# A change to a kernel

A Trainium2 kernel in Tile for eight cores. Each change is traced through the code before it is run; then its result is given, and at the end why.

## The inputs

From the reference program:

~~~python
D_MODEL = 1024
BATCH = 1
SEQ = 512
DEPTH = 1
CHUNK = 64
MIX_WIDTH = D_MODEL
ATTN_WIDTH = MIX_WIDTH // 2
ATTN_HEAD_DIM = 64
ATTN_HEADS = ATTN_WIDTH // ATTN_HEAD_DIM
ATTN_KV_HEADS = max(1, ATTN_HEADS // 4)
ATTN_GROUP = ATTN_HEADS // ATTN_KV_HEADS
WINDOW = 128
WIN_CHUNKS = WINDOW // CHUNK
DN_WIDTH = MIX_WIDTH - ATTN_WIDTH
DN_HEAD_DIM = 128
DN_HEADS = DN_WIDTH // DN_HEAD_DIM
DN_CONV_WIDTH = 4
N_EXPERTS = 32
TOP_K = 4
D_FF = D_MODEL
SWIGLU_LIMIT = 7.0
SWIGLU_ALPHA = 1.702
MOE_BLOCK = 128
NORM_EPS = 1e-6
IN_SIZES = (ATTN_HEADS * ATTN_HEAD_DIM, ATTN_KV_HEADS * ATTN_HEAD_DIM, ATTN_KV_HEADS * ATTN_HEAD_DIM,
            DN_WIDTH, DN_WIDTH, DN_WIDTH, DN_WIDTH, DN_HEADS, DN_HEADS)
IN_WIDTH = sum(IN_SIZES)
IN_SPLITS = tuple(int(s) for s in np.cumsum(IN_SIZES)[:-1])
kernel_name = "hybrid_swa_sink_gdn_moe_block"
~~~

The reference program's inputs, by name, type and shape, before any split over the cores:

~~~text
x: bfloat16 [1, 512, 1024]
norm_mix_w: bfloat16 [1, 1024]
w_in: bfloat16 [1, 1024, 2824]
attn_q_norm_w: bfloat16 [1, 64]
attn_k_norm_w: bfloat16 [1, 64]
attn_sinks: bfloat16 [1, 8]
dn_conv_w: bfloat16 [1, 4, 1536]
dn_a_log: bfloat16 [1, 4]
dn_dt_bias: bfloat16 [1, 4]
dn_out_norm_w: bfloat16 [1, 128]
w_out: bfloat16 [1, 1024, 1024]
norm_ffn_w: bfloat16 [1, 1024]
router_w: bfloat16 [1, 1024, 32]
router_b: bfloat16 [1, 32]
expert_w_gate_up: bfloat16 [1, 32, 1024, 2048]
expert_b_gate_up: bfloat16 [1, 32, 2048]
expert_w_down: bfloat16 [1, 32, 1024, 1024]
expert_b_down: bfloat16 [1, 32, 1024]
~~~

## The kernel

This version passes the check below. Parts that the changes do not touch are left out, as marked.

~~~python
from concourse import mybir, bass
BF = mybir.dt.bfloat16
F = mybir.dt.float32
I32 = mybir.dt.int32
A = mybir.AluOpType
AF = mybir.ActivationFunctionType
X = mybir.AxisListType.X
E8 = ("core_a", "core_b", "hbm")
RG = [list(range(8))]
EPS = 1e-6
C = 128
def input_shard_spec():
    return {
        "expert_w_gate_up": (None, E8, None, None),
        "expert_w_down": (None, E8, None, None),
        "expert_b_gate_up": (None, E8, None),
    }
class Arena:
    def __init__(self, pool, limit):
        self.pool, self.limit, self.held, self.names = pool, limit, [], {}
    def __call__(self, name, shape, dtype, s, e):
        if name in self.names:
            return self.pool.tile(shape, dtype, name=name, tag=name, offset=self.names[name])
        n = 1
        for d in shape[1:]:
            n *= d
        size = -(-n * mybir.dt.size(dtype) // 32) * 32
        self.place(name, size, s, e)
        return self.pool.tile(shape, dtype, name=name, tag=name, offset=self.names[name])
    def place(self, name, size, s, e):
        off = 0
        for o, z, s2, e2 in sorted(self.held):
            if s2 <= e and s <= e2 and o < off + size and off < o + z:
                off = o + z
        assert off + size <= self.limit, (name, off, size, [(q, sum(h[1] for h in self.held if h[2] <= q <= h[3])) for q in range(s, e + 1)])
        self.held.append((off, size, s, e))
        self.names[name] = off
def kernel(tc, ins, outs):
    nc = tc.nc
    V, S, G, T, P = nc.vector, nc.scalar, nc.gpsimd, nc.tensor, nc.sync
# ... lines 41 to 44 left out
    E = mybir.EngineType
    SYNC = mybir.DependencyInfo(mybir.DependencyClass.Sync, mybir.DependencyReason.DATA)
    def merge(gens, until=None):
        while gens:
            for g in list(gens):
                try:
                    next(g)
                except StopIteration:
                    gens.remove(g)
                    if g is until:
                        return
    with tc.sbuf_pool(name="sb", bufs=1) as pool, tc.psum_pool(name="pp", bufs=8) as pp:
        al = Arena(pool, 207 * 1024)
        def ps(dt=F):
            return pp.tile([128, 512] if dt == F else [128, 1024], dt, name="ps", tag="ps")
        spans = {"w00": (0, 60), "w01": (0, 60), "w10": (0, 60), "w11": (0, 52), "w20": (0, 52),
                 "w21": (30, 52), "w02": (30, 60), "w12": (30, 60), "w22": (30, 60)}
        for nm, (s0, e0) in spans.items():
            al.place(nm, 16384, s0, e0)
        for nm, kb, s0 in (
            [("acc", 8, 40), ("S1", 4, 40), ("Sg", 4, 40)]
            + [("y%d_" % e, 2, 40) for e in range(4)]
            + [("sgt%d" % e, 1, 40) for e in range(4)]
            + [("xe0", 2, 40), ("xe1", 2, 40), ("act0", 2, 50), ("act1", 2, 50), ("act2", 2, 50), ("act3", 2, 50), ("ga0", 2, 50), ("ga1", 2, 50), ("eex", 2, 50), ("up", 2, 50)]
        ):
            al.place(nm, kb * 1024, s0, 60)
        x = ins["x"]
        x_sb = al("x_sb", [128, 4, 1024], BF, 0, 10)
        W = al("W", [128, 8, 648], BF, 0, 10)
# ... lines 74 to 85 left out
        rb = al("rb", [64, 32], BF, 0, 39)
        bdn = al("bdn", [32, 1024], BF, 0, 45)
        bcol = al("bcol", [128, 8, 8], BF, 0, 39)
        xo = al("xo", [64, 1024], BF, 0, 39)
# ... lines 90 to 93 left out
        S.dma_start(out=wmix[:], in_=ins["norm_mix_w"][0].rearrange("(p k) -> p k", k=8))
        hd = ap_ // 2
        hf = ap_ % 2
        S.dma_start(out=cw[:, 0:128], in_=cwv[:, bass.ds(hd * 128 + 512, 128)])
        S.dma_start(out=cw[:, 128:256], in_=cwv[:, bass.ds(hd * 128, 128)])
        S.dma_start(out=cw[:, 256:320], in_=cwv[:, bass.ds(hd * 128 + hf * 64 + 1024, 64)])
        S.dma_start(out=cw[:, 320:384], in_=cwv[:, bass.ds(hd * 128 + (1 - hf) * 64 + 1024, 64)])
        hd = sp // 2
        hf = sp % 2
        for t in range(4):
            P.dma_start(out=x_sb[:, t, :], in_=x[0, 128 * t : 128 * (t + 1), :])
            if t == 3:
                P.dma_start(out=W[:, :, 264:392], in_=wv[:, :, bass.ds(hd * 128 + 1280, 128)])
        P.dma_start(out=W[:, :, 392:520], in_=wv[:, :, bass.ds(hd * 128 + 768, 128)])
        P.dma_start(out=W[:, :, 520:584], in_=wv[:, :, bass.ds(hd * 128 + hf * 64 + 1792, 64)])
        P.dma_start(out=W[:, :, 584:648], in_=wv[:, :, bass.ds(hd * 128 + (1 - hf) * 64 + 1792, 64)])
        P.dma_start(out=W[:, :, 0:64], in_=wv[:, :, bass.ds(sp * 64, 64)])
        P.dma_start(out=W[:, :, 64:128], in_=wv[:, :, bass.ds((sp // 4) * 64 + 512, 64)])
        P.dma_start(out=W[:, :, 256:264], in_=wv[:, :, 2816:2824])
        P.dma_start(out=W[:, :, 128:192], in_=wv[:, :, bass.ds((sp // 4) * 64 + 640, 64)])
        P.dma_start(out=W[:, :, 192:256], in_=wv[:, :, bass.ds(hd * 128 + hf * 64 + 2304, 64)])
        P.dma_start(out=par[:, 0:1], in_=ins["dn_a_log"][0, bass.ds(hd, 1)].partition_broadcast(128))
        P.dma_start(out=par[:, 1:2], in_=ins["dn_dt_bias"][0, bass.ds(hd, 1)].partition_broadcast(128))
        P.dma_start(out=wqk2[:, 0:1], in_=ins["attn_q_norm_w"][0].unsqueeze(1))
        P.dma_start(out=wqk2[:, 1:2], in_=ins["attn_k_norm_w"][0].unsqueeze(1))
        P.dma_start(out=sinks[:], in_=ins["attn_sinks"][0, bass.ds(sp, 1)].partition_broadcast(128))
        P.dma_start(out=onw[:], in_=ins["dn_out_norm_w"][0, bass.ds(hf * 64, 64)].partition_broadcast(128))
        wov = ins["w_out"][0]
        P.dma_start(out=wo[0:64, :, :], in_=wov[0:512, :].rearrange("(r p) n -> p r n", p=64))
# ... lines 123 to 125 left out
        P.dma_start(out=wffn[:], in_=ins["norm_ffn_w"][0].partition_broadcast(64))
        P.dma_start(out=rb[:], in_=ins["router_b"][0].partition_broadcast(64))
        P.dma_start(out=xo[:], in_=x[0, bass.ds(sp * 64, 64), :])
        P.dma_start(out=bdn[:], in_=ins["expert_b_down"][0])
        P.dma_start(out=bcol[:], in_=ins["expert_b_gate_up"][0].rearrange("e (a p m) -> p (e a) m", a=2, m=8))
        wgu_d, wd_d = ins["expert_w_gate_up"], ins["expert_w_down"]
        wt = {}
        late = ((0, 2), (3, 0), (3, 1), (1, 2), (2, 2), (3, 2))
        def load_w(e, j, after=None):
            wt[e, j] = w = al(("w00", "w01", "w10")[j] if e == 3 else "w%d%d" % (e, j), [128, 8, 1024], BF, 0, 0)
            src = (
                wgu_d[0, e].rearrange("(p k) n -> p k n", k=8)[:, :, j * 1024 : (j + 1) * 1024]
                if j < 2
                else wd_d[0, e].rearrange("(p k) n -> p k n", k=8)
            )
            n = 8 if (e, j) in late else 4
            for q in range(0, 8, n):
                d = P.dma_start(out=w[:, q : q + n, :], in_=src[:, q : q + n, :])
                if after is not None:
                    tc.add_manual_dep(d.ins, after.ins.name, SYNC)
        for e, j in ((0, 0), (0, 1), (1, 0), (1, 1), (2, 0)):
            load_w(e, j)
        epst = al("epst", [128, 1], F, 0, 60)
        identf = al("identf", [128, 128], F, 0, 60)
        identb = al("identb", [128, 128], BF, 0, 60)
        onesf = al("onesf", [128, 128], F, 0, 60)
        onesb = al("onesb", [128, 128], BF, 0, 60)
        wz = al("wz", [128, 512], BF, 0, 45)
        trile = al("trile", [128, 128], F, 0, 29)
        trib = al("trib", [128, 128], BF, 0, 60)
        selt = al("selt", [128, 4, 64], BF, 0, 60)
        negS = al("negS", [128, 128], BF, 0, 29)
        negI = al("negI", [128, 128], BF, 0, 29)
        blk = al("blk", [128, 3, 128], BF, 0, 29)
        mB = al("mB", [128, 4, 128], BF, 0, 29)
        sel4 = al("sel4", [4, 4, 128], BF, 0, 10)
        neg = al("neg", [1, 64], F, 0, 29)
        iota_i = al("iota_i", [128, C], I32, 0, 10)
        tk_i = al("tk_i", [128, 4, 2], I32, 0, 60)
        tk = al("tk", [128, 4, 2], BF, 0, 60)
        iota1 = al("iota1", [128, C], BF, 0, 60)
        V.memset(onesb[:], 1.0)
        V.memset(wz[:], 0.0)
        V.memset(epst[:], EPS)
        V.memset(neg[:], -1e30)
        G.affine_select(out=identb[:], in_=onesb[:], pattern=[[-1, 128]], compare_op=A.is_equal, fill=0.0, base=0, channel_multiplier=1)
        V.memset(onesf[:], 1.0)
        G.affine_select(out=identf[:], in_=onesf[:], pattern=[[-1, 128]], compare_op=A.is_equal, fill=0.0, base=0, channel_multiplier=1)
        G.affine_select(out=sel4[:], in_=onesb[0:4, :].unsqueeze(1).to_broadcast([4, 4, 128]),
                        pattern=[[-1, 4], [0, 128]], compare_op=A.is_equal, fill=0.0, base=0, channel_multiplier=1)
        pads = [al("pad%d" % g, [128, 516], BF, 0, 19) for g in range(3)]
        for g in range(3):
            V.memset(pads[g][:, 0:3], 0.0)
        G.affine_select(out=trile[:], in_=onesf[:], pattern=[[1, 128]], compare_op=A.is_ge, fill=0.0, base=0, channel_multiplier=-1)
        G.affine_select(out=negS[:], in_=wz[:, 0:128], pattern=[[1, 128]], compare_op=A.is_gt, fill=-1e30, base=0, channel_multiplier=-1)
        G.affine_select(out=negI[:], in_=wz[:, 0:128], pattern=[[1, 128]], compare_op=A.is_ge, fill=-1e30, base=0, channel_multiplier=-1)
        def late_consts():
            G.affine_select(out=trib[:], in_=onesb[:], pattern=[[1, 128]], compare_op=A.is_gt, fill=0.0, base=0, channel_multiplier=-1)
            for i, n in enumerate((2, 8, 32)):
                b3 = blk[:, i, :].rearrange("p (a b) -> p a b", b=n)
                o3 = onesb[:].rearrange("p (a b) -> p a b", b=n)
                G.affine_select(out=b3, in_=o3, pattern=[[-n, 128 // n], [0, n]], compare_op=A.is_ge, fill=0.0, base=0, channel_multiplier=1)
                G.affine_select(out=b3, in_=b3, pattern=[[n, 128 // n], [0, n]], compare_op=A.is_ge, fill=0.0, base=n - 1, channel_multiplier=-1)
# ... lines 189 to 198 left out
        def rsq(o, i, n):
            p = o.shape[0]
            S.activation(o, i, AF.Ln, scale=1.0 / n, bias=epst[0:p, :])
            S.activation(o, o, AF.Exp, scale=-0.5)
        def warm(n):
            pw_ = ps()
            for _ in range(n):
                T.matmul(pw_[:], lhsT=onesb[:], rhs=wz[:], start=True, stop=True)
        def fl(ap):
            return ap.rearrange("p t c -> p (t c)")
        def bc(col4, n):
            return col4.unsqueeze(2).to_broadcast([col4.shape[0], 4, n])
        man = tc.manual_schedule(engines={E.PE, E.Activation, E.DVE, E.Pool})
# ... lines 212 to 223 left out
        def wscale(eng, c0, c1):
            eng.tensor_tensor(Wp[:, :, c0:c1], W[:, :, c0:c1], wmix[:].unsqueeze(2).to_broadcast([128, 8, c1 - c0]), A.mult)
# ... lines 226 to 231 left out
        def evac(eng, t):
            eng(xT[:, :, 128 * t : 128 * (t + 1)], pts[t][:].rearrange("p (k f) -> p k f", k=8))
        def ssq(t):
            if t != 1:
                S.activation(junk[:], x_sb[:, t, :], AF.Square, accum_out=ss[:, t : t + 1])
            else:
                V.scalar_tensor_tensor(out=junk2[:], in0=x_sb[:, t, :], scalar=1.0, in1=x_sb[:, t, :], op0=A.mult, op1=A.mult, accum_out=ss[:, t : t + 1])
# ... lines 239 to 253 left out
        def rowbc(dst, cols, mask=None):
            for t in range(4):
                d = dst[:, 128 * t : 128 * (t + 1)]
                T.matmul(d, lhsT=cols[:, t : t + 1].to_broadcast([128, 128]), rhs=identf[:], start=True, stop=mask is None)
                if mask is not None:
                    T.matmul(d, lhsT=identb[:], rhs=mask[:], start=False, stop=True)
# ... lines 260 to 270 left out
        def proj(g):
            c0 = 264 + 128 * g
            pg = ps()
            pgs.append(pg)
            for k in range(8):
                T.matmul(pg[:], lhsT=Wp[:, k, c0 : c0 + 128], rhs=xT[:, k, :], start=(k == 0), stop=(k == 7))
        def pad_(g):
            V.tensor_tensor(pads[g][:, 3:515], pgs[g][:], Rb[:], A.mult)
        def conv(g):
            pc = ps()
            for j in range(4):
                T.matmul(pc[:], lhsT=diag[:, g, j, :], rhs=pads[g][:, j : j + 512], start=(j == 0), stop=(j == 3))
            S.activation(fT[g][:], pc[:], AF.Silu)
# ... lines 284 to 291 left out
        def attn_norm(t):
            qk = tok[:, t, 0:128]
            sqa = al("sqa%d" % (t % 2), [128, 128], F, 10, 29)
            s2 = ssa[:, 2 * t : 2 * t + 2]
            V.tensor_tensor(sqa[:], qk, qk, A.mult)
            V.tensor_reduce(s2, sqa[:].rearrange("p (a d) -> p a d", a=2), axis=X, op=A.add)
            rsq(s2, s2, 64)
            V.tensor_tensor(qkn[:, t, :].rearrange("p (a d) -> p a d", a=2), qk.rearrange("p (a d) -> p a d", a=2), s2.unsqueeze(2).to_broadcast([128, 2, 64]), A.mult)
        def attn_tr(t):
            if t % 2 == 0:
                aps.append(ps())
            pq = aps[-1]
            c = 128 * (t % 2)
            T.transpose(pq[0:64, c : c + 128], qkn[:, t, 0:64], identf[:])
            T.transpose(pq[0:64, 256 + c : 384 + c], qkn[:, t, 64:128], identf[:])
            if t % 2:
                hl = slice(128 * (t - 1), 128 * (t + 1))
                V.tensor_scalar(aq[:, hl], pq[0:64, 0:256], wqk[:], None, A.mult)
                S.copy(ak[:, hl], pq[0:64, 256:512])
        def tokp(t):
            pt = ps()
            for k in range(8):
                lh = xT[:, k, 128 * t : 128 * (t + 1)]
                T.matmul(pt[:, 0:264], lhsT=lh, rhs=Wp[:, k, 0:264], start=(k == 0), stop=(k == 7), skip_group_check=True)
                if k < 7:
                    T.matmul(pt[:, 0:128], lhsT=lh, rhs=wlo[:, k, :], start=False, stop=False, skip_group_check=True)
                if k == 6:
                    lh7 = xT[:, 7, 128 * t : 128 * (t + 1)]
                    T.matmul(pt[:, 0:128], lhsT=lh7, rhs=wlo[:, 7, :], start=False, stop=False, skip_group_check=True)
            S.activation(tok[:, t, :], pt[:, 0:264], AF.Copy, scale=rs[:, t : t + 1])
# ... lines 322 to 444 left out
        def newt(n):
            return al(n, [128, 2, 128], BF, 20, 29)
        def mm2(p, lh, rh, first=True, last=True):
            for i in range(2):
                T.matmul(p[:, 128 * i : 128 * (i + 1)], lhsT=lh[:, i, :], rhs=rh[:, i, :], start=first and (last or i == 0), stop=last, skip_group_check=True)
        def mmi(p, rh):
            T.matmul(p[:, 0:256], lhsT=identb[:], rhs=fl(rh), start=False, stop=False, skip_group_check=True)
# ... lines 452 to 455 left out
            def msk(eng, dst, i):
                eng.tensor_tensor(dst, Br[:, ts, :], mB[:, i, :].unsqueeze(1).to_broadcast([128, 2, 128]), A.mult)
# ... lines 458 to 504 left out
        def attention():
# ... lines 506 to 544 left out
            PT = al("PT", [128, 4, 128], BF, 20, 29)
            S.copy(fl(PT[:]), pPT[:, 0:512])
            yield
            pO = ps()
# ... lines 549 to 555 left out
        def ogate():
# ... lines 557 to 559 left out
            z4 = tok[:, :, 192:256]
            G.tensor_scalar(ez[:], z4, -80.0, None, A.max)
            G.tensor_tensor(gz[:], z4, onw[:].unsqueeze(1).to_broadcast([128, 4, 64]), A.mult)
            yield
            yield
            S.activation(ez[:], ez[:], AF.Exp, scale=-1.0)
            yield
            S.activation(ez[:], ez[:], AF.Ln, bias=1.0)
            yield
            S.activation(ez[:], ez[:], AF.Exp, scale=-1.0)
            G.tensor_tensor(gz[:], gz[:], ez[:], A.mult)
        gd, ga_ = decay(), attention()
        live = [gd, ga_]
        merge(live, gd)
        live = [solve(0), solve(1), late_decay()] + live + [ogate()]
        merge(live)
        wffp = al("wffp", [64, 8, 128], BF, 20, 39)
        G.tensor_copy(wffp[:], wffn[:].rearrange("p (f k) -> p k f", k=8))
        wfp = wffp[:].rearrange("p k f -> p (k f)")
        rcv = al("rcv", [128, 8, 64], BF, 29, 39)
        hn = [al("hn%d" % i, [128, 4, 512], BF, 29, 49) for i in range(2)]
        gat_ = al("gat_", [128, 4, 32], F, 29, 52)
        col_ = tc.collective(replica_groups=RG, shared_outs=[rcv[:], gat_[:], hn[0][:], hn[1][:]], sems=4)
        cc = col_.__enter__()
        Sf, Sb = None, None
        orr = al("orr", [128, 4], F, 20, 29)
        osb = al("osb", [128, 4, 128], F, 20, 29)
# ... lines 587 to 597 left out
        for t in range(1, 4):
            T.matmul(pw[:, 128 * t : 128 * (t + 1)], lhsT=kw[:, t, :], rhs=xts[t], start=True, stop=True)
        S.activation(fl(wnn[:]), pw[:, 128:512], AF.Copy, scale=-1.0)
        usb = al("usb", [128, 3, 128], F, 20, 29)
        S.copy(fl(usb[:]), pu[:, 128:512])
        snd = al("snd", [128, 8, 64], BF, 20, 29)
        sndv = snd[:].rearrange("p s f -> p (s f)")
        ptr = ps(BF)
        def finish(t0, t1):
            tt = slice(t0, t1)
            o = orr[:, tt]
            rsq(o, o, 128)
            V.tensor_tensor(gz[:, tt, :], osb[:, tt, 0:64], gz[:, tt, :], A.mult)
            V.tensor_tensor(cat[:, tt, 64:128], gz[:, tt, :], o.unsqueeze(2).to_broadcast([128, t1 - t0, 64]), A.mult)
        def flip(t0, t1):
            for t in range(t0, t1):
                T.transpose(ptr[:, 128 * t : 128 * (t + 1)], cat[:, t, :], identb[:])
            S.copy(sndv[:, 128 * t0 : 128 * t1], ptr[:, 128 * t0 : 128 * t1])
        for t in range(4):
# ... lines 617 to 670 left out
        hres = al("hres", [64, 1024], F, 30, 60)
# ... lines 672 to 678 left out
        pth = [ps(), ps()]
        prs = ps()
        plg = ps()
        def wout(k):
            g = k // 4
            for r in range(8):
                mm = T.matmul(pmT[g][:, 64 * (k % 4) : 64 * (k % 4) + 64], lhsT=wov_[:, r, k, :], rhs=rcv[:, r, :], start=False, stop=(r == 7), skip_group_check=True)
            if k % 4 == 3:
                V.tensor_copy(hT[:, 4 * g : 4 * g + 4, :].rearrange("p k f -> p (k f)"), pmT[g][:, 0:256])
                S.activation(sqT[:, 256 * g : 256 * g + 256], pmT[g][:, 0:256], AF.Square)
            return mm
        def sums(g):
            for k in range(4 * g, 4 * g + 4):
                T.matmul(plg[0:64, 0:32], lhsT=hT[:, k, :], rhs=wrf[:, k, :], start=(k == 0), stop=(k == 7))
            for k in range(4 * g, 4 * g + 4):
                T.matmul(prs[0:64, 0:1], lhsT=sqT[:, 64 * k : 64 * k + 64], rhs=onesb[:, 0:1], start=(k == 0), stop=(k == 7))
        def tokmaj(g):
            for k in range(4):
                T.transpose(pth[g][0:64, 128 * k : 128 * k + 128], hT[:, 4 * g + k, :], identf[:])
# ... lines 698 to 706 left out
        load_w(2, 1, after=first)
# ... lines 708 to 718 left out
        V.scalar_tensor_tensor(out=lg[:, 0:32], in0=plg[0:64, 0:32], scalar=rs2[:], in1=rb[:], op0=A.mult, op1=A.add)
        V.max(out=m8[:], in_=lg[:, 0:32])
        V.tensor_scalar(gt[:, 0:1], m8[:, 0:1], -1.0, None, A.mult)
        S.activation(eg[:], lg[:, 0:32], AF.Exp, bias=gt[:, 0:1])
        V.memset(m8[:, 4:8], -3e38)
        V.match_replace(out=mr[:], in_to_replace=m8[:], in_values=lg[:], imm_value=3e38)
        V.scalar_tensor_tensor(out=eg[:], in0=mr[:, 0:32], scalar=3e38, in1=eg[:], op0=A.is_equal, op1=A.mult, accum_out=gt[:, 1:2])
        V.reciprocal(gt[:, 1:2], gt[:, 1:2])
        V.tensor_scalar(pgt_[:], eg[:], gt[:, 1:2], None, A.mult)
        V.scalar_tensor_tensor(out=pay[1][:], in0=pth[1][0:64, :], scalar=rs2[:], in1=wfp[:, 512:1024], op0=A.mult, op1=A.mult)
        for dst, src, i in ((gat_[:], pgt_[:], 1), (hn[0][:], pay[0][:], 2), (hn[1][:], pay[1][:], 3)):
            inc = cc.remote_dma_broadcast_einops(
                dst, src.rearrange_multi_partition("(p t) f -> p t f", t=4), remote_sem=cc.sems[i], repeat="R p t f -> S (R p) t f"
            )
            cc.wait_inc(cc.sems[i], inc, acquire=[dst])
        col_.__exit__(None, None, None)
        pgt = ps()
        T.transpose(pgt[0:32, 0:64], gg[:], identf[0:64, 0:64])
        gT = al("gT", [32, 64], BF, 40, 45)
        S.copy(gT[:], pgt[0:32, 0:64])
        S.preload_act_table_set("sigmoid_and_others")
        warm(3)
        Gm = gat_[:, :, bass.ds(vp * 4, 4)]
        M = al("M", [128, 4, 4], BF, 40, 60)
        V.tensor_scalar(M[:], Gm, 0.0, None, A.is_gt)
        ppos = ps()
        pp3 = ppos[:, 0:16].rearrange("p (t e) -> p t e", t=4)
        for t in range(4):
            T.matmul(pp3, lhsT=trib[:], rhs=M[:, t, :].unsqueeze(1).to_broadcast([128, 4, 4]), start=(t == 0), stop=False, skip_group_check=True)
        for t in range(3):
            T.matmul(pp3[:, t + 1 : 4, :], lhsT=identb[:], rhs=M[:, t, :].unsqueeze(1).to_broadcast([128, 3 - t, 4]), start=False, stop=(t == 2), skip_group_check=True)
        pos = al("pos", [128, 4, 4], F, 40, 60)
        V.scalar_tensor_tensor(out=pos[:], in0=pp3, scalar=1.0, in1=M[:], op0=A.add, op1=A.mult)
        Gmf = al("Gmf", [128, 4, 4], F, 40, 60)
        V.tensor_copy(Gmf[:], Gm)
        warm(2)
        S1 = al("S1", [128, 4, 4, C], BF, 40, 60)
        Sg = al("Sg", [128, 4, 4, C], BF, 40, 60)
        def slots(e):
            for t in range(4):
                G.tensor_scalar(Sg[:, e, t, :], iota1[:], pos[:, t, e : e + 1], Gmf[:, t, e : e + 1], A.is_equal, A.mult)
        slots(0)
        for e in range(4):
            for t in range(4):
                V.tensor_scalar(S1[:, e, t, :], iota1[:], pos[:, t, e : e + 1], None, A.is_equal)
        acc = al("acc", [128, 4, 1024], BF, 40, 60)
        xes = [al("xe%d" % i, [128, 8, C], BF, 40, 60) for i in range(2)]
        acts = [al("act%d" % i, [128, 8, C], BF, 50, 60) for i in range(4)]
        SgT = [al("sgt%d" % e, [C, 4, 128], BF, 40, 60) for e in range(4)]
        Y = [al("y%d_" % e, [C, 1024], BF, 50, 60) for e in range(4)]
        gas = [al("ga%d" % j, [128, 4 * C], F, 50, 60) for j in range(2)]
        ex, up = al("eex", [128, 4 * C], F, 50, 60), al("up", [128, 4 * C], F, 50, 60)
        hn_d = nc.dram_tensor("hn_d", [512, 1024], BF)
        for i in range(2):
            P.dma_start(out=hn_d[:, 512 * i : 512 * i + 512].rearrange("(q t) f -> q t f", t=4), in_=hn[i][:])
        xg = Y
        idx = al("idx", [128, 4], I32, 40, 60)
        def flip_x(e, xe):
            px = ps(BF)
            v = xg[e][:].rearrange("c (k f) -> c k f", k=8)
            for k in range(8):
                T.transpose(px[:, 128 * k : 128 * (k + 1)], v[:, k, :], identb[:])
            n = 4 * C
            V.tensor_copy(xe[:, 0:4, :].rearrange("p k c -> p (k c)"), px[:, 0:n])
            S.copy(xe[:, 4:8, :].rearrange("p k c -> p (k c)"), px[:, n : 2 * n])
        def gather(e, xe, rows=lambda k, t: hn[k // 4][:, t, 128 * (k % 4) : 128 * (k % 4) + 128]):
            for hh in range(2):
                px = ps()
                for k in range(4):
                    for t in range(4):
                        mm = T.matmul(px[:, C * k : C * (k + 1)], lhsT=rows(4 * hh + k, t), rhs=S1[:, e, t, :], start=(t == 0), stop=(t == 3))
                (S.copy if hh else V.tensor_copy)(xe[:, 4 * hh : 4 * hh + 4, :].rearrange("p k c -> p (k c)"), px[:, 0 : 4 * C])
            return mm
        def gate_up(e, w, xe, act, between=lambda: None):
            wgv = w[0][:].rearrange("p k (f m) -> p k m f", m=8)
            wuv = w[1][:].rearrange("p k (f m) -> p k m f", m=8)
            for j in range(2):
                if j:
                    between()
                pgu = []
                for wv_ in (wgv, wuv):
                    pg = ps()
                    for m in range(4):
                        for k in range(8):
                            T.matmul(pg[:, C * m : C * (m + 1)], lhsT=wv_[:, k, 4 * j + m, :], rhs=xe[:, k, :], start=(k == 0), stop=(k == 7))
                    pgu.append(pg)
                ga = gas[j]
                for m in range(4):
                    cl = slice(C * m, C * m + C)
                    V.tensor_scalar(ga[:, cl], pgu[0][:, cl], bcf[:, e, 0, 4 * j + m : 4 * j + m + 1], 7.0, A.add, A.min)
                S.activation(ex[:], ga[:], AF.Sigmoid, scale=1.702)
                for m in range(4):
                    cl = slice(C * m, C * m + C)
                    V.tensor_scalar(up[:, cl], pgu[1][:, cl], bcf[:, e, 1, 4 * j + m : 4 * j + m + 1], -6.0, A.add, A.max)
                V.tensor_tensor(ga[:], ga[:], ex[:], A.mult)
                V.scalar_tensor_tensor(out=act[:, 4 * j : 4 * j + 4, :].rearrange("p m c -> p (m c)"), in0=up[:], scalar=8.0, in1=ga[:], op0=A.min, op1=A.mult)
        def flip_sg(e, sgt):
            pst = ps(BF)
            for t in range(4):
                T.transpose(pst[0:C, 128 * t : 128 * (t + 1)], Sg[:, e, t, :], identb[:])
            S.copy(sgt[:].rearrange("p t c -> p (t c)"), pst[0:C, 0:512])
        def down(wd, act, y):
            py = [ps(), ps()]
            for mh in range(2):
                for hh in range(2):
                    for m in range(4 * mh, 4 * mh + 4):
                        T.matmul(py[hh][0:C, :], lhsT=act[:, m, :], rhs=wd[:, m, 512 * hh : 512 * hh + 512], start=(m == 0), stop=(m == 7))
            for hh in range(2):
                c = 512 * hh
                S.copy(y[:, c : c + 256], py[hh][0:C, 0:256])
                V.tensor_copy(y[:, c + 256 : c + 512], py[hh][0:C, 256:512])
        def scatter(sgt, y):
            for hh in range(2):
                sl = slice(512 * hh, 512 * hh + 512)
                for t in range(4):
                    pz = ps()
                    T.matmul(pz[:], lhsT=sgt[:, t, :], rhs=y[:, sl], start=True, stop=True)
                    V.tensor_tensor(acc[:, t, sl], pz[:], acc[:, t, sl], A.add)
        g0 = gather(0, xes[0])
        pcn = ps()
        for t in range(4):
            T.matmul(pcn[0:1, 0:4], lhsT=onesb[:, 0:1], rhs=M[:, t, :], start=(t == 0), stop=(t == 3))
        cmax = al("cmax", [1, 1], F, 40, 60)
        more = al("more", [1, 1], I32, 40, 60)
        V.tensor_reduce(cmax[:], pcn[0:1, 0:4], axis=X, op=A.max)
        V.tensor_scalar(more[:], cmax[:], float(C), None, A.is_gt)
        pix = ps()
        for e in range(1, 4):
            for t in range(4):
                T.matmul(pix[:, 2 * e : 2 * e + 2], lhsT=S1[:, e, t, :], rhs=tk[:, t, :], start=(e == 1 and t == 0), stop=(e == 3 and t == 3), skip_group_check=True)
        pid = al("pid", [128, 8], F, 40, 60)
        V.tensor_copy(pid[:, 2:8], pix[:, 2:8])
        pi3 = pid[:].rearrange("p (e u) -> p e u", u=2)
        V.tensor_tensor(idx[:, 1:4], pi3[:, 1:4, 0], pi3[:, 1:4, 1], A.add)
        pbs = [ps(), ps()]
        for hh in range(2):
            T.matmul(pbs[hh][0:64, :], lhsT=gT[:], rhs=bdn[:, 512 * hh : 512 * hh + 512], start=True, stop=True)
        id16 = al("id16", [128, 16], F, 40, 45)
        V.tensor_reduce(id16[:], identb[:].rearrange("q (r p) -> q p r", p=16), axis=X, op=A.add)
        for t in range(4):
            V.tensor_copy(selt[:].rearrange("q t (p u) -> q t p u", u=4)[:, t, :, t], id16[:])
        for i in range(2):
            S.copy(hres[:].rearrange("p (f k) -> p k f", k=8)[:, 4 * i : 4 * i + 4, :], pth[i][0:64, :].rearrange("p (k f) -> p k f", k=4))
        for hh in range(2):
            sl = slice(512 * hh, 512 * hh + 512)
            V.tensor_tensor(hres[:, sl], pbs[hh][0:64, :], hres[:, sl], A.add)
        for e in range(1, 4):
            g1 = G.indirect_dma_start(xg[e][:], None, hn_d[:, :], bass.IndirectOffsetOnAxis(ap=idx[:, e : e + 1], axis=0))
            if e == 1:
                g0 = g1
        for e in range(1, 4):
            slots(e)
        G.memset(acc[:], 0.0)
        man.__exit__(None, None, None)
        load_w(0, 2, after=g0)
        def flips(e):
            if e < 3:
                flip_x(e + 1, xes[(e + 1) % 2])
            flip_sg(e, SgT[e])
        for e in range(3):
            gate_up(e, [wt[e, 0], wt[e, 1]], xes[e % 2], acts[e], lambda: flips(e))
            if e == 0:
                load_w(3, 0, after=g0)
                load_w(3, 1, after=g0)
                load_w(1, 2, after=g0)
                load_w(2, 2, after=g0)
            if e == 1:
                load_w(3, 2)
        man = tc.manual_schedule(engines={E.PE, E.Activation, E.DVE, E.Pool})
        man.__enter__()
        gate_up(3, [wt[3, 0], wt[3, 1]], xes[1], acts[3], lambda: flips(3))
        cols = [(0, 512), (512, 768), (768, 1024)]
        np_ = len(cols)
        part = [al("part%d" % i, [128, 4, h - l], BF, 53, 60) for i, (l, h) in enumerate(cols)]
        inb = [al("inb%d" % i, [128, 4, h - l], BF, 53, 60) for i, (l, h) in enumerate(cols)]
        fin = [al("fin%d" % i, [64, h - l], BF, 53, 60) for i, (l, h) in enumerate(cols)]
        gat = [al("gat%d" % i, [64, 8, h - l], BF, 53, 60) for i, (l, h) in enumerate(cols)]
        def dn(q, e):
            l, h = cols[q]
            py = ps()
            for m in range(8):
                T.matmul(py[0:C, 0 : h - l], lhsT=acts[e][:, m, :], rhs=wt[e, 2][:, m, l:h], start=(m == 0), stop=(m == 7))
            mid = (h - l) // 2
            S.copy(Y[e][:, l : l + mid], py[0:C, 0:mid])
            V.tensor_copy(Y[e][:, l + mid : h], py[0:C, mid : h - l])
        _, (m_,) = nc.values_load_multi_w_load_instructions(
            more[:], engines=[E.PE, E.Activation, E.DVE, E.SP], min_val=0, max_val=1, skip_runtime_bounds_check_because="a comparison's 0 or 1"
        )
        over = {E.PE: m_, E.Activation: m_, E.DVE: m_, E.SP: m_}
        dn(0, 0)
        for arm in tc.Switch(over, 2):
            if arm:
                osg = S1[0:C, 1, :, :]
                oact = S1[:, 2:4, :, :].rearrange("p a t c -> p (a t) c") if C == 128 else acts[0][:]
                hnx = al("w00", [128, 8, 1024], BF, 0, 0)
                P.dma_start(out=hnx[:, 0:4, :], in_=hn_d[:, :].rearrange("(q t) f -> q t f", t=4))
                for p in range(1, 512 // C):
                    for o in range(4):
                        ws = []
                        for j, nm in enumerate(("w11", "w20", "w21")):
                            w = al(nm, [128, 8, 1024], BF, 0, 0)
                            ws.append(w)
                            src = (
                                wgu_d[0, o].rearrange("(p k) n -> p k n", k=8)[:, :, j * 1024 : (j + 1) * 1024]
                                if j < 2
                                else wd_d[0, o].rearrange("(p k) n -> p k n", k=8)
                            )
                            P.dma_start(out=w[:], in_=src)
                        for t in range(4):
                            V.tensor_scalar(S1[:, 0, t, :], iota1[:], float(C * p), pos[:, t, o : o + 1], A.add, A.is_equal)
                            V.tensor_scalar(Sg[:, 0, t, :], S1[:, 0, t, :], Gmf[:, t, o : o + 1], None, A.mult)
                        gather(0, xes[0], lambda k, t: hnx[:, t, 128 * k : 128 * k + 128])
                        gate_up(o, ws, xes[0], oact)
                        flip_sg(0, osg)
                        down(ws[2], oact, Y[1])
                        scatter(osg, Y[1])
            dn(0, 1)
        def scat(q):
            l, h = cols[q]
            for t in range(4):
                pz = ps()
                for e in range(4):
                    T.matmul(pz[:, 0 : h - l], lhsT=SgT[e][:, t, :], rhs=Y[e][:, l:h], start=(e == 0), stop=(e == 3))
                V.tensor_tensor(part[q][:, t, :], pz[:, 0 : h - l], acc[:, t, l:h], A.add)
        col_ = tc.collective(replica_groups=RG, shared_outs=[u[:] for u in inb + gat], sems=2 * np_)
        cc = col_.__enter__()
        def send(q):
            inc = cc.remote_dma_broadcast_einops(inb[q][:], part[q][:], remote_sem=cc.sems[q], rearrange="R (S p) t n -> S (R p) t n")
            cc.wait_inc(cc.sems[q], inc, acquire=[inb[q][:]])
        def owner(q):
            l, h = cols[q]
            pz = ps()
            for t in range(4):
                T.matmul(pz[0:64, 0 : h - l], lhsT=selt[:, t, :], rhs=inb[q][:, t, :], start=(t == 0), stop=(t == 3))
            V.tensor_tensor(fin[q][:], pz[0:64, 0 : h - l], hres[:, l:h], A.add)
            inc = cc.remote_dma_broadcast_einops(gat[q][:], fin[q][:], remote_sem=cc.sems[np_ + q], repeat="R p f -> S p R f")
            cc.wait_inc(cc.sems[np_ + q], inc, acquire=[gat[q][:]])
            P.dma_start(out=out[0].rearrange("(r p) d -> p r d", p=64)[:, :, l:h], in_=gat[q][:])
        for q, e in ((0, 2), (1, 0), (0, 3), (1, 1)):
            dn(q, e)
        scat(0)
        send(0)
        for q, e in ((1, 2), (1, 3), (2, 0)):
            dn(q, e)
        owner(0)
        scat(1)
        send(1)
        for e in range(1, 4):
            dn(2, e)
        owner(1)
        scat(2)
# ... lines 970 to 974 left out
~~~

## The check

Each version is built for the chip and then run in the instruction-level simulator with its race detector on. The run must end, and the outputs must be finite and agree with the reference within bounds. A version can fail by a data race, a semaphore race, a deadlock, NaN or inf, wrong values, a read of memory that it has not written, or a refusal by the build. The simulator fills memory that was never written with NaN and refuses most reads of bytes that still belong to an earlier tile. Tile gives a tile its slot at its first write; tiles of one tag take their slots in the order in which the code first writes them, while other ready work may be reordered; a deadlock over slots is found when the kernel is built.

## Change 1, to the kernel above

~~~diff
--- before.py
+++ after.py
@@ -9,6 +9,7 @@
 RG = [list(range(8))]
 EPS = 1e-6
 C = 128
+LIM = (96.0, 112.0)
 def input_shard_spec():
     return {
         "expert_w_gate_up": (None, E8, None, None),
@@ -129,10 +130,11 @@
         P.dma_start(out=bdn[:], in_=ins["expert_b_down"][0])
         P.dma_start(out=bcol[:], in_=ins["expert_b_gate_up"][0].rearrange("e (a p m) -> p (e a) m", a=2, m=8))
         wgu_d, wd_d = ins["expert_w_gate_up"], ins["expert_w_down"]
+        wbuf = {nm: al(nm, [128, 8, 1024], BF, 0, 0) for nm in spans}
         wt = {}
         late = ((0, 2), (3, 0), (3, 1), (1, 2), (2, 2), (3, 2))
         def load_w(e, j, after=None):
-            wt[e, j] = w = al(("w00", "w01", "w10")[j] if e == 3 else "w%d%d" % (e, j), [128, 8, 1024], BF, 0, 0)
+            wt[e, j] = w = wbuf[("w00", "w01", "w10")[j] if e == 3 else "w%d%d" % (e, j)]
             src = (
                 wgu_d[0, e].rearrange("(p k) n -> p k n", k=8)[:, :, j * 1024 : (j + 1) * 1024]
                 if j < 2
@@ -750,46 +752,63 @@
         pos = al("pos", [128, 4, 4], F, 40, 60)
         V.scalar_tensor_tensor(out=pos[:], in0=pp3, scalar=1.0, in1=M[:], op0=A.add, op1=A.mult)
         Gmf = al("Gmf", [128, 4, 4], F, 40, 60)
+        pcn = ps()
+        for t in range(4):
+            T.matmul(pcn[0:1, 0:4], lhsT=onesb[:, 0:1], rhs=M[:, t, :], start=(t == 0), stop=(t == 3))
+        cmax = al("cmax", [1, 4], F, 40, 60)
+        cls = al("cls", [1, 1], I32, 40, 60)
+        V.tensor_reduce(cmax[:, 0:1], pcn[0:1, 0:4], axis=X, op=A.max)
+        V.tensor_scalar(cmax[:, 1:2], cmax[:, 0:1], LIM[0], None, A.is_le)
+        V.tensor_scalar(cmax[:, 2:3], cmax[:, 0:1], LIM[1], 2.0, A.is_gt, A.mult)
+        V.scalar_tensor_tensor(out=cmax[:, 3:4], in0=cmax[:, 0:1], scalar=float(C), in1=cmax[:, 1:2], op0=A.is_gt, op1=A.add)
+        V.tensor_tensor(cls[:], cmax[:, 2:3], cmax[:, 3:4], A.add)
         V.tensor_copy(Gmf[:], Gm)
-        warm(2)
         S1 = al("S1", [128, 4, 4, C], BF, 40, 60)
         Sg = al("Sg", [128, 4, 4, C], BF, 40, 60)
         def slots(e):
             for t in range(4):
                 G.tensor_scalar(Sg[:, e, t, :], iota1[:], pos[:, t, e : e + 1], Gmf[:, t, e : e + 1], A.is_equal, A.mult)
-        slots(0)
-        for e in range(4):
+        def picks(e):
             for t in range(4):
                 V.tensor_scalar(S1[:, e, t, :], iota1[:], pos[:, t, e : e + 1], None, A.is_equal)
+        picks(0)
         acc = al("acc", [128, 4, 1024], BF, 40, 60)
         xes = [al("xe%d" % i, [128, 8, C], BF, 40, 60) for i in range(2)]
         acts = [al("act%d" % i, [128, 8, C], BF, 50, 60) for i in range(4)]
         SgT = [al("sgt%d" % e, [C, 4, 128], BF, 40, 60) for e in range(4)]
         Y = [al("y%d_" % e, [C, 1024], BF, 50, 60) for e in range(4)]
         gas = [al("ga%d" % j, [128, 4 * C], F, 50, 60) for j in range(2)]
-        ex, up = al("eex", [128, 4 * C], F, 50, 60), al("up", [128, 4 * C], F, 50, 60)
+        ex_, up_ = al("eex", [128, 4 * C], F, 50, 60), al("up", [128, 4 * C], F, 50, 60)
         hn_d = nc.dram_tensor("hn_d", [512, 1024], BF)
         for i in range(2):
             P.dma_start(out=hn_d[:, 512 * i : 512 * i + 512].rearrange("(q t) f -> q t f", t=4), in_=hn[i][:])
         xg = Y
         idx = al("idx", [128, 4], I32, 40, 60)
-        def flip_x(e, xe):
+        pid = al("pid", [128, 8], F, 40, 60)
+        id16 = al("id16", [128, 16], F, 40, 60)
+        pbs = [ps(), ps()]
+        for hh in range(2):
+            T.matmul(pbs[hh][0:64, :], lhsT=gT[:], rhs=bdn[:, 512 * hh : 512 * hh + 512], start=True, stop=True)
+        for i in range(2):
+            S.copy(hres[:].rearrange("p (f k) -> p k f", k=8)[:, 4 * i : 4 * i + 4, :], pth[i][0:64, :].rearrange("p (k f) -> p k f", k=4))
+        wt.update({(e, j): wbuf[("w00", "w01", "w10")[j] if e == 3 else "w%d%d" % (e, j)] for e in range(4) for j in range(3)})
+        def flip_x(e, xe, n):
             px = ps(BF)
             v = xg[e][:].rearrange("c (k f) -> c k f", k=8)
             for k in range(8):
                 T.transpose(px[:, 128 * k : 128 * (k + 1)], v[:, k, :], identb[:])
-            n = 4 * C
-            V.tensor_copy(xe[:, 0:4, :].rearrange("p k c -> p (k c)"), px[:, 0:n])
-            S.copy(xe[:, 4:8, :].rearrange("p k c -> p (k c)"), px[:, n : 2 * n])
-        def gather(e, xe, rows=lambda k, t: hn[k // 4][:, t, 128 * (k % 4) : 128 * (k % 4) + 128]):
+            p3 = px[:].rearrange("p (k c) -> p k c", k=8)
+            V.tensor_copy(xe[:, 0:4, 0:n], p3[:, 0:4, 0:n])
+            S.copy(xe[:, 4:8, 0:n], p3[:, 4:8, 0:n])
+        def gather(e, xe, n, rows=lambda k, t: hn[k // 4][:, t, 128 * (k % 4) : 128 * (k % 4) + 128]):
             for hh in range(2):
                 px = ps()
                 for k in range(4):
                     for t in range(4):
-                        mm = T.matmul(px[:, C * k : C * (k + 1)], lhsT=rows(4 * hh + k, t), rhs=S1[:, e, t, :], start=(t == 0), stop=(t == 3))
-                (S.copy if hh else V.tensor_copy)(xe[:, 4 * hh : 4 * hh + 4, :].rearrange("p k c -> p (k c)"), px[:, 0 : 4 * C])
+                        mm = T.matmul(px[:, n * k : n * (k + 1)], lhsT=rows(4 * hh + k, t), rhs=S1[:, e, t, 0:n], start=(t == 0), stop=(t == 3))
+                (S.copy if hh else V.tensor_copy)(xe[:, 4 * hh : 4 * hh + 4, 0:n], px[:, 0 : 4 * n].rearrange("p (k c) -> p k c", k=4))
             return mm
-        def gate_up(e, w, xe, act, between=lambda: None):
+        def gate_up(e, w, xe, act, n, between=lambda: None):
             wgv = w[0][:].rearrange("p k (f m) -> p k m f", m=8)
             wuv = w[1][:].rearrange("p k (f m) -> p k m f", m=8)
             for j in range(2):
@@ -800,18 +819,18 @@
                     pg = ps()
                     for m in range(4):
                         for k in range(8):
-                            T.matmul(pg[:, C * m : C * (m + 1)], lhsT=wv_[:, k, 4 * j + m, :], rhs=xe[:, k, :], start=(k == 0), stop=(k == 7))
+                            T.matmul(pg[:, n * m : n * (m + 1)], lhsT=wv_[:, k, 4 * j + m, :], rhs=xe[:, k, 0:n], start=(k == 0), stop=(k == 7))
                     pgu.append(pg)
-                ga = gas[j]
+                ga, ex, up = gas[j][:, 0 : 4 * n], ex_[:, 0 : 4 * n], up_[:, 0 : 4 * n]
                 for m in range(4):
-                    cl = slice(C * m, C * m + C)
+                    cl = slice(n * m, n * m + n)
                     V.tensor_scalar(ga[:, cl], pgu[0][:, cl], bcf[:, e, 0, 4 * j + m : 4 * j + m + 1], 7.0, A.add, A.min)
-                S.activation(ex[:], ga[:], AF.Sigmoid, scale=1.702)
+                S.activation(ex, ga, AF.Sigmoid, scale=1.702)
                 for m in range(4):
-                    cl = slice(C * m, C * m + C)
+                    cl = slice(n * m, n * m + n)
                     V.tensor_scalar(up[:, cl], pgu[1][:, cl], bcf[:, e, 1, 4 * j + m : 4 * j + m + 1], -6.0, A.add, A.max)
-                V.tensor_tensor(ga[:], ga[:], ex[:], A.mult)
-                V.scalar_tensor_tensor(out=act[:, 4 * j : 4 * j + 4, :].rearrange("p m c -> p (m c)"), in0=up[:], scalar=8.0, in1=ga[:], op0=A.min, op1=A.mult)
+                V.tensor_tensor(ga, ga, ex, A.mult)
+                V.scalar_tensor_tensor(out=act[:, 4 * j : 4 * j + 4, 0:n], in0=up.rearrange("p (m c) -> p m c", m=4), scalar=8.0, in1=ga.rearrange("p (m c) -> p m c", m=4), op0=A.min, op1=A.mult)
         def flip_sg(e, sgt):
             pst = ps(BF)
             for t in range(4):
@@ -834,59 +853,6 @@
                     pz = ps()
                     T.matmul(pz[:], lhsT=sgt[:, t, :], rhs=y[:, sl], start=True, stop=True)
                     V.tensor_tensor(acc[:, t, sl], pz[:], acc[:, t, sl], A.add)
-        g0 = gather(0, xes[0])
-        pcn = ps()
-        for t in range(4):
-            T.matmul(pcn[0:1, 0:4], lhsT=onesb[:, 0:1], rhs=M[:, t, :], start=(t == 0), stop=(t == 3))
-        cmax = al("cmax", [1, 1], F, 40, 60)
-        more = al("more", [1, 1], I32, 40, 60)
-        V.tensor_reduce(cmax[:], pcn[0:1, 0:4], axis=X, op=A.max)
-        V.tensor_scalar(more[:], cmax[:], float(C), None, A.is_gt)
-        pix = ps()
-        for e in range(1, 4):
-            for t in range(4):
-                T.matmul(pix[:, 2 * e : 2 * e + 2], lhsT=S1[:, e, t, :], rhs=tk[:, t, :], start=(e == 1 and t == 0), stop=(e == 3 and t == 3), skip_group_check=True)
-        pid = al("pid", [128, 8], F, 40, 60)
-        V.tensor_copy(pid[:, 2:8], pix[:, 2:8])
-        pi3 = pid[:].rearrange("p (e u) -> p e u", u=2)
-        V.tensor_tensor(idx[:, 1:4], pi3[:, 1:4, 0], pi3[:, 1:4, 1], A.add)
-        pbs = [ps(), ps()]
-        for hh in range(2):
-            T.matmul(pbs[hh][0:64, :], lhsT=gT[:], rhs=bdn[:, 512 * hh : 512 * hh + 512], start=True, stop=True)
-        id16 = al("id16", [128, 16], F, 40, 45)
-        V.tensor_reduce(id16[:], identb[:].rearrange("q (r p) -> q p r", p=16), axis=X, op=A.add)
-        for t in range(4):
-            V.tensor_copy(selt[:].rearrange("q t (p u) -> q t p u", u=4)[:, t, :, t], id16[:])
-        for i in range(2):
-            S.copy(hres[:].rearrange("p (f k) -> p k f", k=8)[:, 4 * i : 4 * i + 4, :], pth[i][0:64, :].rearrange("p (k f) -> p k f", k=4))
-        for hh in range(2):
-            sl = slice(512 * hh, 512 * hh + 512)
-            V.tensor_tensor(hres[:, sl], pbs[hh][0:64, :], hres[:, sl], A.add)
-        for e in range(1, 4):
-            g1 = G.indirect_dma_start(xg[e][:], None, hn_d[:, :], bass.IndirectOffsetOnAxis(ap=idx[:, e : e + 1], axis=0))
-            if e == 1:
-                g0 = g1
-        for e in range(1, 4):
-            slots(e)
-        G.memset(acc[:], 0.0)
-        man.__exit__(None, None, None)
-        load_w(0, 2, after=g0)
-        def flips(e):
-            if e < 3:
-                flip_x(e + 1, xes[(e + 1) % 2])
-            flip_sg(e, SgT[e])
-        for e in range(3):
-            gate_up(e, [wt[e, 0], wt[e, 1]], xes[e % 2], acts[e], lambda: flips(e))
-            if e == 0:
-                load_w(3, 0, after=g0)
-                load_w(3, 1, after=g0)
-                load_w(1, 2, after=g0)
-                load_w(2, 2, after=g0)
-            if e == 1:
-                load_w(3, 2)
-        man = tc.manual_schedule(engines={E.PE, E.Activation, E.DVE, E.Pool})
-        man.__enter__()
-        gate_up(3, [wt[3, 0], wt[3, 1]], xes[1], acts[3], lambda: flips(3))
         cols = [(0, 512), (512, 768), (768, 1024)]
         np_ = len(cols)
         part = [al("part%d" % i, [128, 4, h - l], BF, 53, 60) for i, (l, h) in enumerate(cols)]
@@ -901,22 +867,61 @@
             mid = (h - l) // 2
             S.copy(Y[e][:, l : l + mid], py[0:C, 0:mid])
             V.tensor_copy(Y[e][:, l + mid : h], py[0:C, mid : h - l])
+        ALL = [E.PE, E.Activation, E.DVE, E.Pool, E.SP]
         _, (m_,) = nc.values_load_multi_w_load_instructions(
-            more[:], engines=[E.PE, E.Activation, E.DVE, E.SP], min_val=0, max_val=1, skip_runtime_bounds_check_because="a comparison's 0 or 1"
+            cls[:], engines=ALL, min_val=0, max_val=3, skip_runtime_bounds_check_because="one of four classes"
         )
-        over = {E.PE: m_, E.Activation: m_, E.DVE: m_, E.SP: m_}
-        dn(0, 0)
-        for arm in tc.Switch(over, 2):
-            if arm:
+        for arm in tc.Switch({g: m_ for g in ALL}, 4):
+            n = (int(LIM[1]), int(LIM[0]), C, C)[arm]
+            slots(0)
+            if n < C:
+                for a_ in acts:
+                    G.memset(a_[:, :, n:C], 0.0)
+            for e in range(1, 4):
+                picks(e)
+            gather(0, xes[0], n)
+            pix = ps()
+            for e in range(1, 4):
+                for t in range(4):
+                    T.matmul(pix[:, 2 * e : 2 * e + 2], lhsT=S1[:, e, t, :], rhs=tk[:, t, :], start=(e == 1 and t == 0), stop=(e == 3 and t == 3), skip_group_check=True)
+            V.tensor_copy(pid[:, 2:8], pix[:, 2:8])
+            pi3 = pid[:].rearrange("p (e u) -> p e u", u=2)
+            V.tensor_tensor(idx[:, 1:4], pi3[:, 1:4, 0], pi3[:, 1:4, 1], A.add)
+            for e in range(1, 4):
+                g1 = G.indirect_dma_start(xg[e][:], None, hn_d[:, :], bass.IndirectOffsetOnAxis(ap=idx[:, e : e + 1], axis=0))
+                if e == 1:
+                    g0 = g1
+            load_w(0, 2, after=g0)
+            for e in range(1, 4):
+                slots(e)
+            G.memset(acc[:], 0.0)
+            V.tensor_reduce(id16[:], identb[:].rearrange("q (r p) -> q p r", p=16), axis=X, op=A.add)
+            for t in range(4):
+                V.tensor_copy(selt[:].rearrange("q t (p u) -> q t p u", u=4)[:, t, :, t], id16[:])
+            for hh in range(2):
+                sl = slice(512 * hh, 512 * hh + 512)
+                V.tensor_tensor(hres[:, sl], pbs[hh][0:64, :], hres[:, sl], A.add)
+            def flips(e):
+                if e < 3:
+                    flip_x(e + 1, xes[(e + 1) % 2], n)
+                flip_sg(e, SgT[e])
+            for e in range(4):
+                gate_up(e, [wt[e, 0], wt[e, 1]], xes[e % 2], acts[e], n, lambda: flips(e))
+                if e == 0:
+                    for o, j in ((3, 0), (3, 1), (1, 2), (2, 2)):
+                        load_w(o, j, after=g0)
+                if e == 1:
+                    load_w(3, 2)
+            if arm == 3:
                 osg = S1[0:C, 1, :, :]
                 oact = S1[:, 2:4, :, :].rearrange("p a t c -> p (a t) c") if C == 128 else acts[0][:]
-                hnx = al("w00", [128, 8, 1024], BF, 0, 0)
+                hnx = wbuf["w00"]
                 P.dma_start(out=hnx[:, 0:4, :], in_=hn_d[:, :].rearrange("(q t) f -> q t f", t=4))
                 for p in range(1, 512 // C):
                     for o in range(4):
                         ws = []
                         for j, nm in enumerate(("w11", "w20", "w21")):
-                            w = al(nm, [128, 8, 1024], BF, 0, 0)
+                            w = wbuf[nm]
                             ws.append(w)
                             src = (
                                 wgu_d[0, o].rearrange("(p k) n -> p k n", k=8)[:, :, j * 1024 : (j + 1) * 1024]
@@ -927,11 +932,12 @@
                         for t in range(4):
                             V.tensor_scalar(S1[:, 0, t, :], iota1[:], float(C * p), pos[:, t, o : o + 1], A.add, A.is_equal)
                             V.tensor_scalar(Sg[:, 0, t, :], S1[:, 0, t, :], Gmf[:, t, o : o + 1], None, A.mult)
-                        gather(0, xes[0], lambda k, t: hnx[:, t, 128 * k : 128 * k + 128])
-                        gate_up(o, ws, xes[0], oact)
+                        gather(0, xes[0], C, lambda k, t: hnx[:, t, 128 * k : 128 * k + 128])
+                        gate_up(o, ws, xes[0], oact, C)
                         flip_sg(0, osg)
-                        down(ws[2], oact, Y[1])
-                        scatter(osg, Y[1])
+                        down(ws[2], oact, Y[0])
+                        scatter(osg, Y[0])
+            dn(0, 0)
             dn(0, 1)
         def scat(q):
             l, h = cols[q]
~~~

### Trace

**Step 1, the hunks in order.**
- Hunk 1 adds `LIM = (96.0, 112.0)`.
- Hunk 2 makes the nine weight tiles once, in `wbuf`. `load_w` reuses them, so (0,0) and (3,0) share one tile `w00`.
- Hunk 3 moves `pcn` up, computes `cls` [1,1] I32, drops `warm(2)`, splits `picks(e)` from the S1 loop, moves `slots(0)`, makes `id16` live 40 to 60, and moves the `pbs` matmuls and the `hres` copies up. `flip_x`, `gather` and `gate_up` take a width n.
- Hunk 4 narrows the columns in `gate_up` to n.
- Hunk 5 removes the straight-line section, with its `man.__exit__` and second `man.__enter__`.
- Hunk 6 puts that section into a four-way `tc.Switch`, adding a `G.memset` of the tails of `acts`.
- Hunk 7 makes the overflow loop use `Y[0]`, and puts `dn(0, 0)` inside each arm.

**Step 2, the class value.** Does every count map to a legal arm?
- cmax 90: is_le gives 1, the second term 0, the third 0+1, so 1, and n is 96.
- cmax 100: 0, so n is 112.
- cmax 120: 2+0 gives 2, so n is 128.
- cmax 200: 2+(1+0) gives 3, the overflow arm.

Counts up to 512 are exact in fp32. `cmax` columns 0 to 3 are each written before they are read, all on VectorE under Tile's semaphores. `max_val=3` agrees.

**Step 3, narrow widths.** For n = 96, are unwritten columns read?
- `gather` fills xe[..., 0:96], and `gate_up` reads only `xe[:, k, 0:n]`. The four PSUM blocks end at 384 of 512 columns.
- `dn` reads `acts[e][:, m, :]` over 128 columns. Columns 96 to 127 come from `G.memset(a_[:, :, n:C], 0.0)`, for all four tiles, and the rest from `gate_up`. SBUF only, so legal for GpSimd.
- `flip_x` transposes all 128 gathered rows. Empty slots give index 0 from the zero sums in `pix`, a valid row.
- `flip_sg` reads all 128 columns of Sg, written by `slots(e)`.

No unwritten byte appears here.

**Step 4, Y and S1 in the overflow arm.** `down(ws[2], oact, Y[0])` fills Y[0], `scatter` reads it, and then `dn(0, 0)` overwrites columns 0 to 511. The later `dn(1,0)` and `dn(2,0)` fill the rest. Y[1] to Y[3] are read by `flip_x` for e = 0 to 2 before `dn` writes them. S1[1..3] are reused after `pix` and `gather` have read S1; program order within the arm gives Tile that dependency.

**Step 5, PSUM.** `pbs` is written before the Switch and read in all four arms, so its two slots may stay held through all of them. That leaves six of `bufs=8`. The peak in an arm is two `pgu` tiles beside a flip tile or two, or `py` then `pz`. Six suffice. `pth` has its last readers before the Switch.

**Step 6, lifetimes in the arena.** Moving reads into the arms changes who reads a tile after whom. Which names end before 50 yet are read in the Switch? `bdn` (0,45) and `gT` (40,45) are consumed by `pbs` beforehand, and `id16` was extended to 60. `hn` remains `(29, 49)`, and `gather(0, xes[0], n)` reads `hn[k // 4]` in every arm. Meanwhile the arm writes `acts`, `gas`, `ex_`, `up_`, placed with s = 50. Do they share bytes?

**Step 7, the offsets.** The early placements, in KiB:
- w00 to w20 fill 0 to 80. w21 meets all of these and goes to 80–96; w02, w12, w22 take 96–144.
- acc 144–152, S1 –156, Sg –160, y0..y3 –168, sgt –172, xe –176.
- act0 has span 50–60. The weights with e = 52 still meet it, so act0..act3 take 176–184, ga0 and ga1 –188, eex –190, up –192.

`hn` is 4·512·2 = 4 KiB each, with span 29–49. `s2 <= e` is 50 <= 49 for the act names, false, so 176–192 counts as free to it, while everything below 176 is taken (weights and the s = 40 names all meet it). Only names alive in 29–49 and placed up there earlier can push it away. Printed ones include `bdn` 2 KiB (0,45), whose own scan also arrives at 176 or above, and `wz` 1 KiB (0,45). Names live 0–60, such as `identf`, meet the act names and go beyond 192. `rb`, `xo` and the other (0,39) names may use 144–176, since acc starts at 40. About 13 KiB remain in the hole, and two tiles of 4 KiB fit. Names ending at 29 can use 80–144 and more. Some allocations are left out, so the exact offsets are not certain, but the printed lines put `hn` over act and ga bytes.

**Step 8, what the overlap does.** In the code before, `gather(0)` and the DMA to `hn_d` were the last readers of `hn`, and `gate_up` wrote the overlaid names later. Now, in arm 0, `for a_ in acts: G.memset(a_[:, :, n:C], 0.0)` is the first write of `acts`, so the tile takes its slot there, and it needs `hn` released. `gather(0, xes[0], n)`, which reads `hn`, comes after it in the same arm.

Could GpSimd simply stall while TensorE gathers? S1[0] comes from VectorE, so within one arm that is conceivable. But a tile's release depends on all its accessors, and arms 1, 2 and 3 each contain a `gather(0)` reading the same `hn` tile. Those come after arm 0 in the code. Arm 0's write of act waits for a release that needs arms 1 to 3, and they are scheduled only once arm 0 is done. The same cycle holds for `gas` in `gate_up`, even without the memset. It is a circular wait over a slot, met when the kernel is built.

**Step 9, remaining places.** `wbuf` makes w21, w02, w12, w22 early, but slots come at first write, so the early call costs nothing. In arms, `load_w(3,0)` overwrites `w00` after `gate_up(0)` has read it, tracked within one tile. `E.Pool` joins the engines of the Switch and uses `m_` there; `hnx` aliases `w00` after `gate_up(3)`. These close.

**Step 10, weighing.** The one fault is that `hn` has span 29–49 while its readers sit in four arms, beside first writes of names with span 50. Its form is most likely a slot deadlock found at the build. A weaker alternative is a refused read of `hn` bytes already given to `act`. It fails to appear only if hidden allocations push `hn` above 192 KiB, or if releases are handled per arm. The forecast is a deadlock.

Verdict before the run: it deadlocks (chance of passing: 14 in 100).

### Result

The version deadlocked.

~~~text
concourse.bass_interp.DeadlockException: Deadlock detected!
Tile act3_1221 (needed by I-1272, InstMemset from kernel.py::879) is waiting for a slot of tag 'act3' (without tag= or offset=, a tile's tag is its name) of pool 'sb' (bufs=1); live tiles on the bytes of that tag's free slots: hn0_898.
Tile ga0_1230 (needed by I-1432, InstTensorScalarPtr from kernel.py::827) is waiting for a slot of tag 'ga0' (without tag= or offset=, a tile's tag is its name) of pool 'sb' (bufs=1); live tiles on the bytes of that tag's free slots: hn0_898.
If tiles on the same bytes must be live at the same time, give one of them other bytes, for example with offset= or a larger ring window.
Core 0, ins I-1337, InstRegisterMove from kernel.py::891 deadlocked waiting for instruction I-1272, InstMemset from kernel.py::879 to start in instruction I-1337
Core 0, ins I-1338, InstDMACopy from kernel.py::891 deadlocked waiting for instruction I-1337, InstRegisterMove from kernel.py::891 to start in instruction I-1338
Core 0, ins I-1340, InstRegisterMove from kernel.py::891 deadlocked waiting for instruction I-1338, InstDMACopy from kernel.py::891 to start in instruction I-1340
Core 0, ins I-1345, InstDMACopy from kernel.py::145 deadlocked waiting for instruction I-1338, InstDMACopy from kernel.py::891 to complete in instruction I-1345
Core 0, ins I-1346, InstTensorScalarPtr from kernel.py::770 deadlocked waiting for instruction I-1344, InstDMACopy from kernel.py::891 to start in instruction I-1346
Core 0, ins I-1347, InstTensorScalarPtr from kernel.py::770 deadlocked waiting for instruction I-1346, InstTensorScalarPtr from kernel.py::770 to start in instruction I-1347
Core 0, ins I-1348, InstTensorScalarPtr from kernel.py::770 deadlocked w
~~~

## Trying a fix

Step 8 found this: the memset I-1272 at line 879 needs act3's bytes, and I-1432 at line 827 needs ga0's; both lie on hn0_898, held for `gather(0, xes[0], n)` in four arms. The repair needs every read of `hn` before the Switch, which needs no new space.

~~~diff
--- before.py
+++ after.py
@@ -854,4 +854,5 @@
                     T.matmul(pz[:], lhsT=sgt[:, t, :], rhs=y[:, sl], start=True, stop=True)
                     V.tensor_tensor(acc[:, t, sl], pz[:], acc[:, t, sl], A.add)
+        gather(0, xes[0], C)
         cols = [(0, 512), (512, 768), (768, 1024)]
         np_ = len(cols)
@@ -880,5 +881,4 @@
             for e in range(1, 4):
                 picks(e)
-            gather(0, xes[0], n)
             pix = ps()
             for e in range(1, 4):
~~~

`picks(0)` already precedes the Switch, so the gather can run there at width C. Then it and the two DMAs into `hn_d` are the last printed readers of `hn`, and its release needs no arm. `gate_up` still reads n columns, a subset of those filled. PSUM holds `pbs` plus one gather tile or two, within eight. The main risk is a fault in the four long arms that the build had not reached; a pass is likelier than not. Chance of passing: 72 in 100.

The patched version passed the check.

The run confirms that, with the arms' `gather(0, xes[0], n)` gone, nothing deadlocks on `hn0`; it does not show which arm held it, and the patched version was not run on a chip. The patch cures the fault. "The repair needs every read of `hn` before the Switch" is too strong: the message also allows other bytes, as a longer reservation for `hn` would give it. Given up: a narrow first gather in arms 0 and 1.

## Why change 1 failed

The rule comes from the message: tiles on the same bytes must not need to be live together, so a tile's last reader has to be able to finish before the first write of a tile placed on its bytes. Before the change, `gather(0, xes[0])` and the DMAs to `hn_d` read `hn` once, outside any Switch, and `acts` and `gas` were first written after them.

On a chip. The build stops while the instructions are being ordered, so no program exists and nothing reaches a chip.

The trace in hindsight. The forecast of a deadlock was right. Steps 6 to 8 decided it, and they hold: the span, the `act` and `ga` offsets, recounted and correct, and the readers of `hn` in every arm. Step 7's "About 13 KiB remain" counts only the printed `bdn` and `wz`, 16 less 2 and 1. The exact place of `hn` rested on left-out allocations, as the step says; the message settles it for `hn0`, and names no overlap of `hn1`. Two of step 10's three doubts are settled: no hidden allocation lifted `hn0` clear, and the failure was the build's deadlock and not a refused read. The third, that releases might be handled per arm, is not settled by name. The patched version passed with one gather before the Switch, which shows that the gathers in the arms made the wait; that the later arms hold the release remains an inference, supported by the wait of `ga0`.

To carry over. When reads of a tile move into several Switch arms, check its hand-given lifetime against every tile placed on its bytes: a first write in an early arm may wait for readers in the later arms.
